# A change to a kernel

A Trainium2 kernel in Tile for eight cores. Each change is traced through the code before it is run; then its result is given, and at the end why.

## The inputs

From the reference program:

~~~python
D_MODEL = 1024
BATCH = 1
SEQ = 1024
DEPTH = 2
CHUNK = 64
HEAD_DIM = 64
N_HEADS = D_MODEL // HEAD_DIM
A_BLOCK = 128
A_GROUP_CH = 128
A_WIDTH = D_MODEL
A_GROUPS = A_WIDTH // A_GROUP_CH
B_HEADS = N_HEADS
IDX_HEADS = 8
IDX_DIM = 64
TOPK_MAX = 256
Q_BLOCK = 128
C_HEADS = N_HEADS
C_KV_HEADS = N_HEADS // 8
WINDOW = 128
WINDOW_CHUNKS = WINDOW // CHUNK
N_BUCKETS = 32
MAX_DISTANCE = 128
D_FF = 4 * D_MODEL
EPS = 1e-6
N_EVEN = (DEPTH + 1) // 2
N_ODD = DEPTH // 2
EVEN_IN_WIDTHS = (A_WIDTH, A_WIDTH, B_HEADS * HEAD_DIM, HEAD_DIM, HEAD_DIM,
                  IDX_HEADS * IDX_DIM, IDX_DIM, IDX_HEADS)
EVEN_OUT_WIDTH = A_WIDTH + B_HEADS * HEAD_DIM
ODD_IN_WIDTH = C_HEADS * HEAD_DIM + 2 * C_KV_HEADS * HEAD_DIM
kernel_name = "hybrid_streaming_gmlp_dsa_swa_block"
_drawn_inputs = setup_float32
def setup_float32(seed: int = 0) -> dict:
    key = jax.random.key(0)
    ks = jax.random.split(key, 16)
    f32 = jnp.float32
    nrm = lambda k, shape, scale: jax.random.normal(k, shape, f32) * scale
    return {
        "x": nrm(ks[0], (BATCH, SEQ, D_MODEL), 1.0),
        "rel_bias": nrm(ks[1], (N_BUCKETS, N_HEADS), 0.5),
        "norm_g": 1.0 + nrm(ks[2], (DEPTH, 4, D_MODEL), 0.05),
        "ffn_w1": nrm(ks[3], (DEPTH, D_MODEL, D_FF), D_MODEL ** -0.5),
        "ffn_w2": nrm(ks[4], (DEPTH, D_FF, D_MODEL), D_FF ** -0.5),
        "ab_w_in": nrm(ks[5], (N_EVEN, D_MODEL, sum(EVEN_IN_WIDTHS)), D_MODEL ** -0.5),
        "ab_w_out": nrm(ks[6], (N_EVEN, EVEN_OUT_WIDTH, D_MODEL), EVEN_OUT_WIDTH ** -0.5),
        "a_w_s": nrm(ks[7], (N_EVEN, A_GROUPS, A_BLOCK, A_BLOCK), A_BLOCK ** -0.5),
        "a_b_s": 1.0 + nrm(ks[8], (N_EVEN, A_GROUPS, A_BLOCK), 0.01),
        "a_ln_g": 1.0 + nrm(ks[9], (N_EVEN, A_WIDTH), 0.05),
        "a_ln_b": nrm(ks[10], (N_EVEN, A_WIDTH), 0.02),
        "c_w_in": nrm(ks[11], (N_ODD, D_MODEL, ODD_IN_WIDTH), D_MODEL ** -0.5),
        "c_w_out": nrm(ks[12], (N_ODD, C_HEADS * HEAD_DIM, D_MODEL), (C_HEADS * HEAD_DIM) ** -0.5),
        "c_sinks": nrm(ks[13], (N_ODD, C_HEADS), 1.0),
    }
def setup_float32(seed=0):
    import zlib
    import numpy as np
    out = dict(_drawn_inputs(seed))
    spreads = {}
    factors = {}
    for name, (base, spread) in spreads.items():
        noise = np.random.default_rng([zlib.crc32(name.encode()), seed]).standard_normal(out[name].shape)
        drawn = base * np.exp(spread * noise) if base else spread * noise
        out[name] = __import__('jax').numpy.asarray(drawn.astype(out[name].dtype))
    for name, factor in factors.items():
        out[name] = (out[name] * factor).astype(out[name].dtype)
    return out
def setup_inputs():
    return {k: jnp.asarray(v).astype(jnp.bfloat16) for k, v in setup_float32(0).items()}
~~~

## The kernel

This version passes the check below. Parts that the changes do not touch are left out, as marked.

~~~python
import math
from contextlib import ExitStack
import ml_dtypes
import numpy as np
import concourse.bass as bass
from concourse import mybir
from concourse.libnrt import PhysicalAddress
from concourse.replica_groups import get_dma_mask_from_physical, logical_to_physical_core_id
BF = mybir.dt.bfloat16
F32 = mybir.dt.float32
ACT = mybir.ActivationFunctionType
ALU = mybir.AluOpType
AX = mybir.AxisListType
NEG = -30000.0
NEG2 = -65536.0
BIG = -1.0e30
EPS = 1e-6
NIT = 8
DEPTH_DMA = 3
GATE = 4
RG = [list(range(8))]
def input_shard_spec():
    return {"x": (None, ("core_a", "core_b", "hbm"), None)}
def _bucket_onehot():
    rel = np.arange(-255, 128)
    n = np.abs(rel)
    nf = np.maximum(n, 1).astype(np.float32)
    large = 8 + (np.log(nf / np.float32(8)) / np.float32(math.log(16.0)) * np.float32(8)).astype(np.int32)
    large = np.minimum(large, 15)
    b = np.where(rel > 0, 16, 0) + np.where(n < 8, n, large)
    oh = np.zeros((32, 384), np.float32)
    oh[b, np.arange(383)] = 1.0
    oh[15, :383] -= 1.0
    return oh.astype(ml_dtypes.bfloat16)
def kernel(tc, ins, outs):
    nc = tc.nc
    out = outs[0]
    bf = lambda a: np.ascontiguousarray(a).astype(ml_dtypes.bfloat16)
    SYNC = mybir.DependencyInfo(mybir.DependencyClass.Sync, mybir.DependencyReason.DATA)
    c_id = nc.inline_tensor(bf(np.concatenate([np.eye(128), np.eye(128)[::-1]], axis=1)), name="c_id")
# ... lines 41 to 54 left out
    vec_d = nc.dram_tensor("vec_d", [16, 384], BF)
    x = ins["x"]
    kpn = lambda w: w.rearrange("(k p) n -> p k n", p=128)
    w3 = kpn(ins["ab_w_in"][0])
    wo3 = kpn(ins["ab_w_out"][0])
# ... lines 60 to 62 left out
    ET = mybir.EngineType
# ... lines 64 to 66 left out
    with es, tc.manual_schedule(engines={ET.PE, ET.Activation, ET.DVE, ET.Pool, ET.SP}):
        pool = lambda name, bufs=1, st=es, **k: st.enter_context(tc.sbuf_pool(name=name, bufs=bufs, **k))
        cp = pool("const")
        ap = pool("act")
        wr = pool("wring", 6)
        psB = es.enter_context(tc.psum_pool(name="psB", bufs=2))
        psC = es.enter_context(tc.psum_pool(name="psC", bufs=2))
        pss = ExitStack()
        es.enter_context(pss)
        psA = pss.enter_context(tc.psum_pool(name="psA", bufs=2))
        ep = pool("early", 1, early)
        rings = [wr] * 6
        state = {"n": 0}
        wdmas = []
        def big():
            return psA.tile([128, 1024], F32, name="big")
        def bank(dt=F32):
            return psB.tile([128, 512 if dt == F32 else 1024], dt, name="bank" + ("f" if dt == F32 else "b"), tag="bank")
        def psmall(dt):
            return psC.tile([128, 1024], dt, name="smallb", tag="small")
        def small():
            return psC.tile([128, 512], F32, name="small", tag="small")
        def wdma(o, i):
            d = nc.sync.dma_start(out=o, in_=i)
            if len(wdmas) >= DEPTH_DMA:
                tc.add_manual_dep(d.ins, wdmas[-DEPTH_DMA].ins.name, SYNC, reason="weight load pacing")
            if state.get("after"):
                state["after"][1] -= 1
                tc.add_manual_dep(d.ins, state["after"][0].ins.name, SYNC, reason="exchange first")
                if not state["after"][1]:
                    state["after"] = None
            wdmas.append(d)
        def load_w(src):
            t = rings[state["n"] % len(rings)].tile([128, 8, 1024], BF, name="w")
            state["n"] += 1
            for k in range(0, 8, 2):
                wdma(t[:, k:k + 2, :], src[:, k:k + 2, :])
            return t
        xt = ap.tile([128, 1024], BF, name="xt")
        nc.sync.dma_start(out=xt[:], in_=x[0])
        mhalf = cp.tile([128, 1], F32, name="mhalf")
        nc.vector.memset(mhalf[:], -0.5)
        junkV = cp.tile([128, 1024], BF, name="junkV")
        heat = cp.tile([128, 256], BF, name="heat")
        nc.vector.memset(heat[:], 0.5)
        warm = cp.tile([128, 1], F32, name="warm")
        nc.scalar.activation(warm[:], mhalf[:], ACT.Gelu)
        ngr = ep.tile([64, 128], BF, name="ngr")
        nc.scalar.dma_start(out=ngr[:], in_=ng.rearrange("l i (k p) -> (l i k) p", p=128))
        rows = cp.tile([4, 1024], BF, name="rows")
        idf = cp.tile([128, 256], BF, name="idf")
        nc.sync.dma_start(out=idf[:], in_=c_id[:, :])
        ident, flip = idf[:, 0:128], idf[:, 128:256]
        widx = ep.tile([128, 8, 712], BF, name="widx", tag="widx")
# ... lines 121 to 124 left out
        onesf = cp.tile([128, 128], F32, name="onesf")
        nc.vector.memset(onesf[:], 1.0)
        mine = ep.tile([128, 322], BF, name="mine")
        nc.vector.memset(mine[:, 320:322], 1.0)
        adm = ep.tile([128, 1024], BF, name="adm")
        nc.vector.memset(adm[:, 896:1024], 0.0)
        nc.vector.memset(adm[0:64, 960:1024], BIG)
        NPW = 4 * NIT + 2
        NPX = NPW + 3
        bnd = ep.tile([128, 3], F32, name="bnd")
        nc.gpsimd.memset(bnd[:, 0:2], 768.0)
        nc.gpsimd.memset(bnd[:, 2:3], 512.0)
        pwt = ep.tile([128, NPX], F32, name="pwt")
        nc.gpsimd.dma_start(out=pwt[:], in_=c_pw[0:1, :].to_broadcast([128, NPX]))
        oh = ep.tile([32, 384], BF, name="oh")
        nc.gpsimd.dma_start(out=oh[:], in_=c_oh[:, :])
        rb = ep.tile([32, 16], BF, name="rb")
        nc.gpsimd.dma_start(out=rb[:], in_=ins["rel_bias"][:, :])
        selt = cp.tile([8, 8, 128], BF, name="selt")
        nc.gpsimd.dma_start(out=selt[:], in_=c_sel.rearrange("a (b c) -> a b c", b=8))
        skb = cp.tile([128, 2, 16], BF, name="skb")
        xg = ExitStack()
        G = ep.tile([128, 15, 322], BF, name="G")
        nc.vector.memset(G[:, 0:7, :], 0.0)
        cc = xg.enter_context(tc.collective(replica_groups=RG, shared_outs=[G[:, 7:15, :]], sems=1))
        junkA = cp.tile([128, 1024], BF, name="junkA")
        def col(name, bufs=2, n=1):
            return cp.tile([128, n], F32, name=name, bufs=bufs)
        def rpow(v):
            r = col("rpow", 3)
            nc.gpsimd.tensor_tensor(out=r[:], in0=v, in1=mhalf[:], op=ALU.pow)
            return r
        def meansq(src, name):
            s = col(name)
            n = src.shape[1]
            nc.scalar.activation(junkA[:, 0:n], src, ACT.Square, scale=1.0 / 32.0, accum_out=s[:])
            return s
        def row_scale(r, p):
            dg = ap.tile([128, 128], F32, name="dg")
            nc.vector.tensor_scalar(out=dg[:], in0=ident, scalar1=r[:], scalar2=None, op0=ALU.mult)
            nc.tensor.matmul(p[:, 0:128], lhsT=onesf[:], rhs=dg[:], start=True, stop=True)
            return p
        def keep_warm(n):
            p = bank()
            for _ in range(n):
                nc.tensor.matmul(p[:, 0:256], lhsT=heat[:, 0:128], rhs=heat[:], start=True, stop=True)
        keep_warm(12)
        ms = meansq(xt[:], "msx")
        vv = col("vv")
        nc.vector.tensor_scalar(out=vv[:], in0=ms[:], scalar1=EPS, scalar2=None, op0=ALU.add)
        gpb = bank(BF)
        nc.tensor.transpose(gpb[:, 0:64], ngr[:], ident[0:64, 0:64])
        gT = cp.tile([128, 64], F32, name="gT")
        nc.vector.tensor_copy(gT[:], gpb[:, 0:64])
        gcol = lambda l, i: gT[:, (l * 4 + i) * 8:(l * 4 + i) * 8 + 8]
        def transpose_half(src, n):
            t = bank(BF)
            for k in range(4):
                nc.tensor.transpose(t[:, k * 128:(k + 1) * 128], src[:, n * 512 + k * 128:n * 512 + (k + 1) * 128], ident)
            return t
        xT = ap.tile([128, 8, 128], BF, name="xT", bufs=2)
        tt = []
        for ks, t in ((range(4), bank(BF)), (range(4, 6), psA.tile([128, 1024], BF, name="ta", tag="big")), (range(6, 8), psA.tile([128, 1024], BF, name="ta", tag="big"))):
            for i_, k in enumerate(ks):
                nc.tensor.transpose(t[:, i_ * 128:(i_ + 1) * 128], xt[:, k * 128:(k + 1) * 128], ident)
            tt.append((ks[0], len(ks), t[:, 0:len(ks) * 128].rearrange("p (k q) -> p k q", q=128)))
        pw_ = small()
        for _ in range(5):
            nc.tensor.matmul(pw_[:, 0:256], lhsT=heat[:, 0:128], rhs=heat[:], start=True, stop=True)
        for k0, nk, t3 in tt:
            if k0 == 6:
                for i_ in range(nk):
                    nc.scalar.activation(xT[:, k0 + i_, :], t3[:, i_, :], ACT.Copy, scale=gcol(0, 0)[:, k0 + i_:k0 + i_ + 1])
            else:
                nc.vector.tensor_tensor(out=xT[:, k0:k0 + nk, :], in0=t3, in1=gcol(0, 0)[:, k0:k0 + nk].unsqueeze(2).to_broadcast([128, nk, 128]), op=ALU.mult)
        r0 = rpow(vv[:])
        pk = small()
        for ks, which, half in ((ks, w_, h_) for ks in (range(4), range(4, 8)) for w_ in range(2) for h_ in range(2)):
# ... lines 203 to 210 left out
        vec = ep.tile([16, 384], BF, name="vec")
        nc.scalar.copy(vec[:], vps[0:16, 0:384])
        rB = ep.tile([128, 128], F32, name="rB0")
# ... lines 214 to 220 left out
        sent = cp.tile([128, 2], F32, name="sent")
        state["after"] = [nc.gpsimd.memset(sent[:, 0:1], 0.0), DEPTH_DMA]
        iqT = ep.tile([128, 4, 128], BF, name="iqT")
        ps = small()
        for k in range(8):
            nc.tensor.matmul(ps[:, 0:8], lhsT=xT[:, k, :], rhs=widx[:, k, 704:712], start=k == 0, stop=k == 7)
        iw = ep.tile([128, 8], F32, name="iw")
        nc.vector.tensor_copy(iw[:], ps[:, 0:8])
        diag = ep.tile([128, 8, 128], BF, name="diag")
        for hh in range(8):
            nc.vector.tensor_scalar(out=diag[:, hh, :], in0=ident, scalar1=iw[:, hh:hh + 1], scalar2=None, op0=ALU.mult)
        gB = {}
        def spread(j, n, p):
            nc.tensor.matmul(p, lhsT=selt[0:4, j, :], rhs=rows[:, n * 512:(n + 1) * 512], start=True, stop=True)
        def gains(j, new):
            ps = [new(), new()]
            gB[j] = cp.tile([128, 1024], BF, name="gB", bufs=2)
            for n in range(2):
                spread(j, n, ps[n][:])
            for n in range(2):
                nc.scalar.copy(gB[j][:, n * 512:(n + 1) * 512], ps[n][:])
# ... lines 242 to 252 left out
        hmt = cp.tile([128, 64], BF, name="hmt")
        nc.sync.dma_start(out=hmt[:], in_=c_hm[0:1, bass.ds(pid * 64, 64)].to_broadcast([128, 64]))
        tc.add_manual_dep(d_.ins, state["after"][0].ins.name, SYNC, reason="exchange first")
        wq_v = load_w(w3[:, :, 1024:2048])
        D = {}
        D["gm"] = gm = ep.tile([128, 5, 1024], BF, name="gm", tag="widx")
# ... lines 259 to 263 left out
        Bt = cp.tile([128, 16, 256], BF, name="Bt")
        nc.sync.dma_start(out=Bt[:], in_=bass.AP(tensor=vec_d[:, :].tensor, offset=0, ap=[[1, 128], [384, 16], [1, 256]]))
        pidv = nc.vector.partition_id()
        ikT = ep.tile([128, 8, 128], BF, name="ikT")
        nc.vector.tensor_copy(ikT[:], G[:, bass.ds(pidv, 8), 128:256])
        xnT = ap.tile([128, 8, 128], BF, name="xT", bufs=2)
        nc.gpsimd.tensor_tensor(out=xnT[:], in0=xT[:], in1=rB[:].unsqueeze(1).to_broadcast([128, 8, 128]), op=ALU.mult)
        wsr = ep.tile([128, 8, 128], BF, name="wsr")
        nc.gpsimd.dma_start(out=wsr[:], in_=ins["a_w_s"][0].rearrange("g t s -> t g s"))
        bsr = ep.tile([8, 128], BF, name="bsr")
# ... lines 274 to 277 left out
        kT = ap.tile([128, 2, 8, 128], BF, name="kT")
# ... lines 279 to 282 left out
        Vx = ap.tile([128, 8, 65], BF, name="Vx")
        nc.gpsimd.tensor_copy(Vx[:], G[:, bass.ds(pidg, 8), 256:321])
        scp = [psA.tile([128, 512], F32, name="scp", tag="big") for _ in range(2)]
        rlt = {}
        mn2 = ep.tile([128, 2], F32, name="mn2")
        mx2 = ep.tile([128, 2], F32, name="mx2")
        mn, mx = (ep.tile([128, 1], F32, name=n_) for n_ in ("mn", "mx"))
        sc = ep.tile([128, 1024], BF, name="sc")
        def iqk(st):
            n, hp = st // 4, st % 4
            rls = rlt[st] = ep.tile([128, 1024], BF, name="rl", bufs=4)
            bs = [bank(), bank()] if st % 2 == 0 else [small(), small()]
            for e in range(2):
                nc.tensor.matmul(bs[e][:], lhsT=iqT[e * 64:e * 64 + 64, hp, :], rhs=ikT[e * 64:e * 64 + 64, n * 4:n * 4 + 4, :], start=True, stop=True)
            nc.scalar.activation(rls[:, 0:512], bs[0][:], ACT.Relu)
            if st in (5, 6):
                nc.scalar.activation(rls[:, 512:1024], bs[1][:], ACT.Relu)
            else:
                nc.vector.tensor_scalar(out=rls[:, 512:1024], in0=bs[1][:], scalar1=0.0, scalar2=None, op0=ALU.max)
        def iacc(st):
            n, hp = st // 4, st % 4
            for e in range(2):
                hh = hp * 2 + e
                nc.tensor.matmul(scp[n][:], lhsT=diag[:, hh, :], rhs=rlt[st][:, e * 512:(e + 1) * 512], start=hh == 0, stop=hh == 7)
        def bracket(n):
            sl = slice(n * 512, (n + 1) * 512)
            nc.vector.tensor_reduce(out=mn2[:, n:n + 1], in_=scp[n][:], axis=AX.X, op=ALU.min)
            nc.vector.tensor_tensor_reduce(out=sc[:, sl], in0=scp[n][:], in1=adm[:, sl], scale=1.0, scalar=-3.0e38, op0=ALU.add, op1=ALU.max, accum_out=mx2[:, n:n + 1])
# ... lines 311 to 318 left out
        wsT = ep.tile([128, 8, 128], BF, name="wsT")
# ... lines 320 to 326 left out
        wd, ab = (ep.tile([128, 1], F32, name=n_) for n_ in ("wd", "ab"))
# ... lines 328 to 333 left out
        sp = ep.tile([128, NPW], F32, name="sp")
        nc.vector.tensor_scalar(out=sp[:], in0=pwt[:, 0:NPW], scalar1=wd[:], scalar2=None, op0=ALU.mult)
        spn = lambda it: sp[:, NIT + 3 * it:min(NIT + 3 * it + 3, NPW)]
        lohi = ep.tile([128, 2], F32, name="lohi")
        lo, hi = lohi[:, 0:1], lohi[:, 1:2]
        def halves():
            return [psA.tile([128, 512], F32, name="half", tag="big") for _ in range(2)]
        def proj(wt, p):
            for n in range(2):
                for k in range(8):
                    nc.tensor.matmul(p[n][:], lhsT=xnT[:, k, :], rhs=wt[:, k, n * 512:(n + 1) * 512], start=k == 0, stop=k == 7)
            return p
        vs = ep.tile([128, 6], F32, name="vs")
        vg = ep.tile([128, 1024], F32, name="vg", tag="f4")
        def f_v(n):
            if n == 0:
                D["vp"] = proj(wq_v, [small(), small()])
            sl = slice(n * 512, (n + 1) * 512)
            nc.scalar.activation(vg[:, sl], D["vp"][n][:], ACT.Gelu, accum_out=vs[:, n:n + 1])
# ... lines 353 to 365 left out
        def f_vh(n):
            sl = slice(n * 512, (n + 1) * 512)
            nc.scalar.activation(D["vh"][:, sl], vg[:, sl], ACT.Identity, scale=D["rv"][:], bias=vs[:, 5:6])
            for i_, op in ((0, ALU.mult), (1, ALU.add)):
                nc.gpsimd.tensor_tensor(out=D["vh"][:, sl], in0=D["vh"][:, sl], in1=D["gm"][:, i_, sl], op=op)
        def f_u(n):
            sl = slice(n * 512, (n + 1) * 512)
            nc.scalar.activation(D["ug"][:, sl], D["up"][n][:], ACT.Gelu)
        qT = ap.tile([128, 8, 128], BF, name="qT", tag="qT")
        qps = []
        def f_um(n):
            D["up"] = proj(wq_u, halves())
        def f_qm(m2):
            keep_warm(8 if m2 == 0 else 2)
            ps = small()
            qps.append(ps)
            for m in range(4):
                c0 = (m2 * 4 + m) * 128
                for k in range(8):
                    nc.tensor.matmul(ps[:, m * 128:(m + 1) * 128], lhsT=wq_q[:, k, c0:c0 + 128], rhs=xnT[:, k, :], start=k == 0, stop=k == 7)
        def f_q(n):
            nc.scalar.activation(qT[:, n * 4:n * 4 + 4, :], qps[n][:].rearrange("p (m q) -> p m q", m=4), ACT.Copy, scale=0.125)
        def f_svm(n):
            D["svp"] = svp = halves()
            for n in range(2):
                nc.tensor.matmul(svp[n][:], lhsT=bsr[:], rhs=selt[0:8, n * 4:n * 4 + 4, :], start=True, stop=False)
                for g in range(4):
                    c0 = (n * 4 + g) * 128
                    nc.tensor.matmul(svp[n][:, g * 128:(g + 1) * 128], lhsT=wsT[:, n * 4 + g, :], rhs=D["vh"][:, c0:c0 + 128], start=False, stop=g == 3)
        def f_sv(n):
            sl = slice(n * 512, (n + 1) * 512)
            nc.scalar.copy(D["sv"][:, sl], D["svp"][n][:])
            nc.gpsimd.tensor_tensor(out=D["sv"][:, sl], in0=D["sv"][:, sl], in1=D["ug"][:, sl], op=ALU.mult)
        aTt = ap.tile([128, 8, 128], BF, name="xT", bufs=2)
        def f_aT(n):
            t = transpose_half(D["sv"], n)
            nc.scalar.copy(aTt[:, n * 4:n * 4 + 4, :], t[:, 0:512].rearrange("p (k q) -> p k q", k=4))
        map_ = []
        def f_mixa(n, ks):
            if ks[0] == 0:
                map_.append(small())
            for k in ks:
                nc.tensor.matmul(map_[n][:], lhsT=aTt[:, k, :], rhs=wo_a[:, k, n * 512:(n + 1) * 512], start=k == 0, stop=k == 7)
        wo_a = load_w(wo3[:, 0:8, :])
        wo_b = load_w(wo3[:, 8:16, :])
        fills = [[(f_v, 0), (f_um, 0)], [(f_v, 1), (f_v2, 0)], [(f_v2, 1)], [(f_vh, 0)], [(f_vh, 1), (f_qm, 0)], [(f_u, 0), (f_u, 1), (f_svm, 0), (f_qm, 1)], [(f_q, 0), (f_sv, 0)], [(f_sv, 1)]]
        for it in range(NIT):
            s = sp[:, it:it + 1]
            last = it == NIT - 1
            cc_ = col("cc_", 2, 3)
            nc.scalar.activation(junkA[:], sc[:], ACT.Sign, bias=tt_[:, 2:3], scale=-1.0, accum_out=cc_[:, 2:3])
            for e in range(2):
                nc.vector.tensor_scalar(out=junkV[:], in0=sc[:], scalar1=tt_[:, e:e + 1], scalar2=None, op0=ALU.is_lt, op1=ALU.add, accum_out=cc_[:, e:e + 1])
            w_ = 2 if last else 3
            bb_, ee, dd = col("bb_", 2, 3), col("ee", 2, 3), col("dd")
            nc.vector.tensor_scalar(out=bb_[:, 0:w_], in0=spn(it + 1), scalar1=tt_[:, 0:1], scalar2=None, op0=ALU.add)
            nc.vector.scalar_tensor_tensor(out=ee[:], in0=cc_[:], scalar=1.0, in1=bnd[:], op0=ALU.mult, op1=ALU.is_le, accum_out=dd[:])
            tt_ = lohi if last else col("tt_", 2, 3)
            nc.vector.scalar_tensor_tensor(out=tt_[:], in0=s.to_broadcast([128, w_]), scalar=dd[:], in1=bb_[:, 0:w_], op0=ALU.mult, op1=ALU.add)
            for f, n in fills[it]:
                f(n)
        Lt, mlt = {}, {}
        def dsa_qk(hh):
            L = Lt[hh] = big()
            for n in range(2):
                nc.tensor.matmul(L[:, n * 512:(n + 1) * 512], lhsT=qT[:, hh // 2, :], rhs=kT[:, hh % 2, n * 4:n * 4 + 4, :], start=True, stop=n == 0)
            nc.tensor.matmul(L[:, 768:1024], lhsT=flip, rhs=Bt[:, hh, :], start=False, stop=True)
        nsel = ep.tile([128, 1], F32, name="nsel")
        nc.scalar.activation(junkA[:], sc[:], ACT.Sign, bias=hi, scale=-1.0, accum_out=nsel[:])
        f_q(1)
        f_aT(0)
        f_aT(1)
        dsa_qk(0)
        dsa_qk(1)
        nc.scalar.activation(warm[:], mhalf[:], ACT.Exp)
        f_mixa(0, range(8))
        f_mixa(1, range(8))
        mixa = ap.tile([128, 1024], BF, name="mixa", tag="mixa")
        nc.scalar.copy(mixa[:, 0:512], map_[0][:])
        aa = ep.tile([128, 1024], BF, name="rl", bufs=4)
        nc.vector.tensor_scalar(out=aa[:], in0=sc[:], scalar1=hi, scalar2=NEG2, op0=ALU.is_lt, op1=ALU.mult)
        bb = ep.tile([128, 1024], BF, name="rl", bufs=4)
        nc.vector.tensor_scalar(out=bb[:], in0=sc[:], scalar1=lo, scalar2=NEG2, op0=ALU.is_lt, op1=ALU.mult)
        kk = ep.tile([128, 1], F32, name="kk")
        nc.vector.tensor_scalar(out=kk[:], in0=nsel[:], scalar1=-0.5 * NEG2, scalar2=(256 - 512 + 0.25) * -NEG2, op0=ALU.mult, op1=ALU.add)
        pf = ep.tile([128, 1024], BF, name="rl", bufs=4)
        nc.vector.tensor_tensor_scan(out=pf[:], data0=aa[:], data1=bb[:], initial=kk[:], op0=ALU.add, op1=ALU.subtract)
        madd = ap.tile([128, 1024], BF, name="madd", tag="madd")
        nc.vector.tensor_tensor(out=madd[:], in0=pf[:], in1=bb[:], op=ALU.min)
        nc.vector.tensor_tensor(out=madd[:], in0=madd[:], in1=aa[:], op=ALU.max)
        sink = cp.tile([128, 16], F32, name="sink")
        nc.gpsimd.tensor_sub(sink[:], skb[:, 0, :], skb[:, 1, :])
        nsink = cp.tile([128, 16], F32, name="nsink")
# ... lines 459 to 464 left out
        bo = ap.tile([128, 1024], BF, name="bo")
        bT = ap.tile([128, 8, 128], BF, name="xT", bufs=2)
        Pt, PTt = {}, {}
        def dsa_ml(hh):
            ml = at.tile([128, 1024], F32, name="ml")
            nmx = col("nmx", 4)
            nc.vector.tensor_tensor_reduce(out=ml[:], in0=Lt[hh][:], in1=madd[:], scale=-1.0, scalar=3.0e38, op0=ALU.add, op1=ALU.min, accum_out=nmx[:])
            mlt[hh] = (ml, nmx)
        def dsa_exp(hh):
            ml, nmx = mlt[hh]
            P = Pt[hh] = at.tile([128, 1024], BF, name="P")
            nc.scalar.activation(P[:], ml[:], ACT.Exp, bias=nmx[:], scale=-1.0)
        def dsa_t(hh):
            tp = bank(BF)
            for b in range(8):
                nc.tensor.transpose(tp[:, b * 128:(b + 1) * 128], Pt[hh][:, b * 128:(b + 1) * 128], ident)
            PT = PTt[hh] = at.tile([128, 1024], BF, name="PT")
            if hh % 2 == 0 and hh < 14:
                nc.scalar.copy(PT[:], tp[:])
            else:
                nc.vector.tensor_copy(PT[:], tp[:])
        ovs = {}
        def dsa_pv(hh):
            hq, j = hh // 4, hh % 4
            if j == 0:
                ovs[hq] = small()
            ov = ovs[hq]
            for b in range(8):
                nc.tensor.matmul(ov[:, j * 65:j * 65 + 65], lhsT=PTt[hh][:, b * 128:(b + 1) * 128], rhs=Vx[:, b, :], start=b == 0, stop=b == 7)
            if j == 3:
                o3 = ov[:, 0:260].rearrange("p (j d) -> p j d", j=4)
                rc = col("rc", 2, 4)
                nc.vector.reciprocal(rc[:].unsqueeze(2), o3[:, :, 64:65])
                nc.vector.tensor_tensor(out=bo[:, hq * 256:(hq + 1) * 256].rearrange("p (j d) -> p j d", j=4), in0=o3[:, :, 0:64], in1=rc[:].unsqueeze(2).to_broadcast([128, 4, 64]), op=ALU.mult)
        def dsa_bT(hq):
            tb = bank(BF)
            for k in range(2):
                nc.tensor.transpose(tb[:, k * 128:(k + 1) * 128], bo[:, hq * 256 + k * 128:hq * 256 + (k + 1) * 128], ident)
            nc.scalar.copy(bT[:, hq * 2:hq * 2 + 2, :], tb[:, 0:256].rearrange("p (k q) -> p k q", k=2))
        mp = []
        def wo_b_part(n, ks):
            if ks[0] == 0:
                mp.append(psA.tile([128, 512], F32, name="mph", tag="big"))
                nc.tensor.matmul(mp[n][:], lhsT=ident, rhs=mixa[:, n * 512:(n + 1) * 512], start=True, stop=False)
            for k in ks:
                nc.tensor.matmul(mp[n][:], lhsT=bT[:, k, :], rhs=wo_b[:, k, n * 512:(n + 1) * 512], start=False, stop=k == 7)
        for hh in range(2):
            dsa_ml(hh)
            dsa_exp(hh)
        for hh in range(16):
# ... lines 515 to 520 left out
            if hh < 14:
                dsa_exp(hh + 2)
            if hh % 4 == 3 and hh > 4:
                dsa_bT(hh // 4 - 1)
            if hh == 14:
# ... lines 526 to 539 left out
        attn.close()
        lp = pool("late", 1, es, reuse_waits="tile")
        def post(ps_, gb, extra, fill=None, warm_n=12):
            tg = lp.tile([128, 1024], F32, name="tg", tag="f4", bufs=2)
            a = meansq(ps_[0][:], "pA")
            b = meansq(ps_[1][:], "pB")
            def gain(n):
                sl = slice(n * 512, (n + 1) * 512)
                nc.vector.tensor_tensor(out=tg[:, sl], in0=ps_[n][:], in1=gb[:, sl], op=ALU.mult)
            gain(0)
            vv = col("vv")
            nc.vector.scalar_tensor_tensor(out=vv[:], in0=a[:], scalar=extra, in1=b[:], op0=ALU.add, op1=ALU.add)
            r = rpow(vv[:])
            gain(1)
            if fill:
                fill()
            keep_warm(warm_n)
            return tg, r
        def residual_T(tg, r, h, g, early_ms=False):
            xb = ap.tile([128, 1024], BF, name="xbf")
            dst = ap.tile([128, 8, 128], BF, name="xT", bufs=2)
            tt = []
            ms = lambda: (meansq(xb[:, 0:512], "mA"), meansq(xb[:, 512:1024], "mB"))
            for n in range(2):
                sl = slice(n * 512, (n + 1) * 512)
                nc.vector.scalar_tensor_tensor(out=xb[:, sl], in0=tg[:, sl], scalar=r[:], in1=h[:, sl], op0=ALU.mult, op1=ALU.add)
                for m in range(2):
                    t = (bank if n == 0 else psmall)(BF)
                    ks = [4 * n + 2 * m, 4 * n + 2 * m + 1]
                    for i_, k in enumerate(ks):
                        nc.tensor.transpose(t[:, i_ * 128:(i_ + 1) * 128], xb[:, k * 128:(k + 1) * 128], ident)
                    tt.append((t, ks))
            me = col("me")
            def mean():
                a, b = ms()
                return lambda: nc.vector.scalar_tensor_tensor(out=me[:], in0=a[:], scalar=EPS, in1=b[:], op0=ALU.add, op1=ALU.add)
            if early_ms:
                fin = mean()
            for t, ks in tt:
                if ks[0] == 4 and early_ms:
                    fin()
                nk = len(ks)
                t3 = t[:, 0:nk * 128].rearrange("p (k q) -> p k q", k=nk)
                if ks[0] in (0, 4) and not early_ms:
                    for i_, k in enumerate(ks):
                        nc.scalar.activation(dst[:, k, :], t3[:, i_, :], ACT.Copy, scale=g[:, k:k + 1])
                else:
                    nc.vector.tensor_tensor(out=dst[:, ks[0]:ks[0] + nk, :], in0=t3, in1=g[:, ks[0]:ks[0] + nk].unsqueeze(2).to_broadcast([128, nk, 128]), op=ALU.mult)
            if not early_ms:
                mean()()
            h2 = ap.tile([128, 1024], F32, name="h", bufs=2)
            return h2, dst, me
        def residual(h2, tg, r, h):
            nc.vector.scalar_tensor_tensor(out=h2[:], in0=tg[:], scalar=r[:], in1=h[:], op0=ALU.mult, op1=ALU.add)
        def ffn(xT, w1, w2, side=()):
            fp = [small(), small()]
            hts = {}
            def up(j, parts=(range(8),)):
                b_ = bank()
                for ks, m in ((ks, m) for ks in parts for m in range(4)):
                    c0 = (j % 2) * 512 + m * 128
                    for k in ks:
                        nc.tensor.matmul(b_[:, m * 128:(m + 1) * 128], lhsT=w1[j // 2][:, k, c0:c0 + 128], rhs=xT[:, k, :], start=k == 0 and (m == 0 or len(parts) == 1), stop=k == 7, skip_group_check=len(parts) > 1)
                rl = lp.tile([128, 512], F32, name="frl", tag="f4", bufs=2)
                nc.vector.tensor_scalar(out=rl[:], in0=b_[:], scalar1=0.0, scalar2=None, op0=ALU.max)
                hT = hts[j] = lp.tile([128, 516], BF, name="hT", tag="b2", bufs=6)
                nc.scalar.activation(hT[:, 0:512], rl[:], ACT.Square)
            def down(j):
                for n in range(2):
                    for m in range(4):
                        kt = j * 4 + m
                        nc.tensor.matmul(fp[n][:], lhsT=hts[j][:, m * 128:(m + 1) * 128], rhs=w2[kt // 8][:, kt % 8, n * 512:(n + 1) * 512], start=kt == 0, stop=kt == 31)
            up(0, (range(4), range(4, 8)))
            for j in range(8):
                if j < 7:
                    up(j + 1)
                if j < len(side):
                    side[j]()
                down(j)
            return fp
        def ffn_weights(l):
            w1, w2 = [], []
            for j in range(4):
                w1.append(load_w(kpn(ins["ffn_w1"][l])[:, :, j * 1024:(j + 1) * 1024]))
                w2.append(load_w(kpn(ins["ffn_w2"][l])[:, j * 8:(j + 1) * 8, :]))
            return w1, w2
        def ffn_eps(me):
            e4 = col("e4")
            nc.vector.scalar_tensor_tensor(out=e4[:], in0=me[:], scalar=EPS, in1=me[:], op0=ALU.mult, op1=ALU.mult)
            return e4
        tg, r = post(mp, gB[0], EPS, lambda: gains(1, small))
        pss.close()
        psD = es.enter_context(tc.psum_pool(name="psD", bufs=4, reuse_waits="tile"))
        one = lambda: psD.tile([128, 512], F32, name="one")
        w1, w2 = ffn_weights(0)
        h, xT, me = residual_T(tg, r, xt, gcol(0, 2))
        residual(h, tg, r, xt)
        e4 = ffn_eps(me)
        Bc = lp.tile([128, 16, 128], BF, name="Bc")
        nc.gpsimd.tensor_copy(Bc[0:64, :, :], Bt[0:64, :, 128:256])
        nc.gpsimd.tensor_copy(Bc[64:128, :, 0:64], Bt[64:128, :, 128:192])
        nc.gpsimd.tensor_tensor(out=Bc[64:128, :, 64:128], in0=Bt[64:128, :, 64:128], in1=hmt[64:128, :].unsqueeze(1).to_broadcast([64, 16, 64]), op=ALU.add)
        mine2 = lp.tile([128, 258], BF, name="mine2")
        v3 = mine2[:, 128:258].rearrange("p (j d) -> p j d", j=2)
        nc.gpsimd.memset(v3[:, :, 64:65], 1.0)
        G2 = lp.tile([128, 9, 258], BF, name="G2")
        nc.gpsimd.memset(G2[:, 0, :], 0.0)
        fp = ffn(xT, w1, w2)
        wk = ap.tile([128, 8, 128], BF, name="wk", tag="madd")
        wdma(wk[:], c3[:, :, 1024:1152])
        wv = ap.tile([128, 8, 128], BF, name="wv", tag="mixa")
        wdma(wv[:], c3[:, :, 1152:1280])
        wcq = load_w(c3[:, :, 0:1024])
        wco = load_w(co3)
        late_w = len(wdmas)
        w1, w2 = ffn_weights(1)
        late_pieces = wdmas[late_w:]
        cc = xg.enter_context(tc.collective(replica_groups=RG, shared_outs=[G2[:, 1:9, :]], sems=1))
        Ls = []
        def bias_logits():
            for g in range(4):
                Ls.append(one())
                nc.tensor.matmul(Ls[g][:], lhsT=flip, rhs=Bc[:, (g // 2) * 8 + g % 2:(g // 2) * 8 + 8:2, :], start=True, stop=True)
        tg, r = post(fp, gB[1], e4[:], bias_logits, 9)
        hp_ = h
        h, xT, me = residual_T(tg, r, hp_, gcol(1, 0), True)
        r2 = rpow(me[:])
        pk = small()
        for ks in (range(4), range(4, 8)):
            for k in ks:
                nc.tensor.matmul(pk[:, 0:128], lhsT=wk[:, k, :], rhs=xT[:, k, :], start=k == 0, stop=k == 7, skip_group_check=True)
            for k in ks:
                nc.tensor.matmul(pk[:, 128:256], lhsT=xT[:, k, :], rhs=wv[:, k, :], start=False, stop=k == 7, skip_group_check=True)
        qT2 = ap.tile([128, 8, 128], BF, name="qT2", tag="qT")
        def q_proj(kv, ps):
            for m in range(4):
                for k in range(8):
                    nc.tensor.matmul(ps[:, m * 128:(m + 1) * 128], lhsT=wcq[:, k, (kv * 4 + m) * 128:(kv * 4 + m + 1) * 128], rhs=xT[:, k, :], start=k == 0, stop=k == 7)
        def q_evac(kv, ps):
            nc.vector.scalar_tensor_tensor(out=qT2[:, kv * 4:kv * 4 + 4, :], in0=ps[:].rearrange("p (m q) -> p m q", m=4), scalar=0.125, in1=rB[:].unsqueeze(1).to_broadcast([128, 4, 128]), op0=ALU.mult, op1=ALU.mult)
        pq = [small(), bank()]
        rps = row_scale(r2, pq[1])
        q_proj(0, pq[0])
        rB = lp.tile([128, 128], F32, name="rB")
        nc.vector.tensor_copy(rB[:], rps[:, 0:128])
        nc.scalar.activation(v3[:, :, 0:64], pk[:, 128:256].rearrange("p (j d) -> p j d", j=2), ACT.Copy, scale=r2[:])
        m3 = mine2[:, 0:128].rearrange("p (j c) -> p j c", j=2)
        for kv in range(2):
            for half in range(2):
                mlast = nc.vector.tensor_tensor(out=m3[half * 64:half * 64 + 64, kv, :], in0=pk[kv * 64:kv * 64 + 64, 64:128], in1=rB[kv * 64:kv * 64 + 64, 64:128], op=ALU.mult)
        (recv,) = cc.sems
        inc = cc.remote_dma_broadcast_einops(G2[:, 1:9, :], mine2[:], remote_sem=recv, repeat="R p f -> S p R f")
        cc.wait_inc(recv, inc, acquire=[G2[:, 1:9, :]])
        xg.close()
        mlast = nc.gpsimd.memset(sent[:, 1:2], 0.0)
        for d in late_pieces[GATE:GATE + DEPTH_DMA]:
            tc.add_manual_dep(d.ins, mlast.ins.name, SYNC, reason="exchange first")
        pq[1] = bank()
        q_proj(1, pq[1])
        kdA = lp.tile([128, 2, 128], BF, name="kdA")
        kdB = lp.tile([128, 2, 128], BF, name="kdB")
        for kv in range(2):
            for half in range(2):
                nc.vector.tensor_tensor(out=kdA[half * 64:half * 64 + 64, kv, 0:64], in0=pk[kv * 64:kv * 64 + 64, 0:64], in1=rB[kv * 64:kv * 64 + 64, 0:64], op=ALU.mult)
        q_evac(0, pq[0])
        nc.gpsimd.tensor_copy(kdB[:, :, 0:64], kdA[:, :, 0:64])
        nc.gpsimd.tensor_copy(kdB[:, :, 64:128], m3)
        Va = lp.tile([128, 130], BF, name="Va")
        nc.gpsimd.tensor_copy(Va[0:64, :], mine2[0:64, 128:258])
        def swa_qk(kv, c, kk_):
            for j in range(4):
                for par in range(2):
                    o = par * 64
                    nc.tensor.matmul(Ls[kv * 2 + par][c * 64:c * 64 + 64, j * 128:(j + 1) * 128], lhsT=qT2[o:o + 64, kv * 4 + j, c * 64:c * 64 + 64], rhs=kk_[o:o + 64, kv, :], start=False, stop=True, skip_group_check=True)
        swa_qk(0, 1, kdB)
        nc.vector.tensor_copy(kdA[:, :, 64:128], G2[:, bass.ds(pidv, 1), 0:128].rearrange("p a (j c) -> p (a j) c", j=2))
        nc.gpsimd.tensor_copy(Va[64:128, :], G2[64:128, bass.ds(pidg, 1), 128:258].rearrange("p a c -> p (a c)"))
        q_evac(1, pq[1])
        swa_qk(0, 0, kdA)
        gains(2, small)
        swa_qk(1, 1, kdB)
        swa_qk(1, 0, kdA)
        keep_warm(10)
        bo2 = ap.tile([128, 1024], BF, name="bo")
        b4 = bo2[:].rearrange("p (h d) -> p h d", d=64)
        skp, nskp = (t[:].rearrange("p (v j a) -> p v a j", v=2, a=2) for t in (sink, nsink))
        L3 = [L[:].rearrange("p (j c) -> p j c", j=4) for L in Ls]
        pes, PTs, oo, sbs = {}, {}, {}, {}
        def swa_max(g):
            kv, par = g // 2, g % 2
            mx4 = col("mx4", 4, 4)
            nc.vector.tensor_reduce(out=mx4[:], in_=L3[g], axis=AX.X, op=ALU.max)
            pe = pes[g] = lp.tile([128, 516], BF, name="pe", tag="b2", bufs=6)
            nm, sd = col("nm", 4, 4), col("sd", 4, 4)
            nc.vector.scalar_tensor_tensor(out=nm[:], in0=mx4[:], scalar=-1.0, in1=nskp[:, kv, par], op0=ALU.mult, op1=ALU.min)
            nc.vector.tensor_tensor(out=sd[:], in0=skp[:, kv, par], in1=nm[:], op=ALU.add)
            sbs[g] = (nm, sd)
        def swa_exp(g):
            pe = pes[g]
            nm, sd = sbs[g]
            for j in range(4):
                nc.scalar.activation(pe[:, j * 128:(j + 1) * 128], L3[g][:, j, :], ACT.Exp, bias=nm[:, j:j + 1])
            nc.scalar.activation(pe[:, 512:516], sd[:], ACT.Exp)
        def swa_t(g):
            tp = bank(BF)
            for j in range(4 if g else 0):
                nc.tensor.transpose(tp[:, 512 + j * 128:640 + j * 128], ident, ident)
            for j in range(4):
                nc.tensor.transpose(tp[:, j * 128:(j + 1) * 128], pes[g][:, j * 128:(j + 1) * 128], ident)
            PT = PTs[g] = lp.tile([128, 516], BF, name="PT2", tag="b2", bufs=6)
            if g == 0:
                nc.vector.tensor_copy(PT[:, 0:512], tp[:, 0:512])
            else:
                nc.scalar.copy(PT[:, 0:512], tp[:, 0:512])
        def swa_pv(g):
            kv, PT = g // 2, PTs[g]
            ov = oo[g] = small() if g < 2 else one()
            for j in range(4):
                c0 = j * 128
                nc.tensor.matmul(ov[0:64, j * 65:(j + 1) * 65], lhsT=PT[:, c0:c0 + 64], rhs=Va[:, kv * 65:kv * 65 + 65], start=True, stop=True)
                nc.tensor.matmul(ov[64:128, j * 65:(j + 1) * 65], lhsT=PT[:, c0 + 64:c0 + 128], rhs=mine2[:, 128 + kv * 65:193 + kv * 65], start=True, stop=True)
        def swa_o(g):
            kv, par = g // 2, g % 2
            o3 = oo[g][:, 0:260].rearrange("p (j d) -> p j d", j=4)
            den = col("den", 2, 4)
            nc.vector.tensor_tensor(out=den[:].unsqueeze(2), in0=o3[:, :, 64:65], in1=pes[g][:, 512:516].unsqueeze(2), op=ALU.add)
            nc.vector.reciprocal(den[:], den[:])
            nc.vector.tensor_tensor(out=b4[:, kv * 8 + par:kv * 8 + 8:2, :], in0=o3[:, :, 0:64], in1=den[:].unsqueeze(2).to_broadcast([128, 4, 64]), op=ALU.mult)
        bT = ap.tile([128, 8, 128], BF, name="xT", bufs=2)
        def swa_bT(kv):
            t = transpose_half(bo2[:], kv)
            t3 = t[:, 0:512].rearrange("p (k q) -> p k q", k=4)
            if kv == 0:
                nc.scalar.copy(bT[:, 0:4, :], t3)
            else:
                nc.vector.tensor_copy(bT[:, 4:8, :], t3)
        for g in range(3):
            swa_max(g)
        swa_exp(0)
        swa_exp(1)
        swa_t(0)
        swa_max(3)
        swa_t(1)
        swa_pv(0)
        swa_exp(2)
        swa_o(0)
        swa_pv(1)
        swa_exp(3)
        swa_t(2)
        swa_o(1)
        swa_t(3)
        swa_bT(0)
        swa_pv(2)
        swa_o(2)
        swa_pv(3)
        mp = [one(), one()]
        def wo_part(kv, n):
            for k in range(kv * 4, kv * 4 + 4):
                nc.tensor.matmul(mp[n][:], lhsT=bT[:, k, :], rhs=wco[:, k, n * 512:(n + 1) * 512], start=k == 0, stop=k == 7)
        swa_o(3)
        wo_part(0, 0)
        swa_bT(1)
        residual(h, tg, r, hp_)
        wo_part(0, 1)
        wo_part(1, 0)
        wo_part(1, 1)
        tg, r = post(mp, gB[2], EPS, lambda: gains(3, one))
        hp_ = h
        h, xT, me = residual_T(tg, r, hp_, gcol(1, 2))
        residual(h, tg, r, hp_)
        e4 = ffn_eps(me)
        fp = ffn(xT, w1, w2)
        every = wr.tile([128, 8, 1024], BF, name="w")
        nc.gpsimd.memset(every[:], 0.0)
        o3 = out[0].rearrange("(r p) f -> p r f", p=128)
        with tc.collective(replica_groups=RG, shared_outs=[every[:]], sems=2) as cc:
            tg, r = post(fp, gB[3], e4[:])
            ho = ap.tile([128, 1024], BF, name="xbf")
            for n in range(2):
                sl = slice(n * 512, (n + 1) * 512)
                nc.vector.scalar_tensor_tensor(out=ho[:, sl], in0=tg[:, sl], scalar=r[:], in1=h[:, sl], op0=ALU.mult, op1=ALU.add)
            for arm in tc.SwitchCoreId([ET.Pool], n=128):
                rank = arm.logical % 8
                phys = lambda r_: logical_to_physical_core_id(arm.logical - rank + r_, arm.node_id_4)
                to = PhysicalAddress.from_phys(phys(0), node_id=arm.node_id_4)
                masks = [get_dma_mask_from_physical(phys(r_), phys(0)) for r_ in range(1, 8)]
# ... lines 826 to 829 left out
                else:
                    cc.wait_entry_barrier(synchronizes=[every[:]])
                    for n in range(2):
                        cc.wait_inc(cc.sems[n], sum(bin(m).count("1") for m in masks), acquire=[every[:, :, n * 512:(n + 1) * 512]])
        nc.sync.dma_start(out=o3[:, 0, :], in_=ho[:])
        for n in range(2):
            sl = slice(n * 512, (n + 1) * 512)
            nc.sync.dma_start(out=o3[:, 1:8, sl], in_=every[:, 1:8, sl])
~~~

## The check

Each version is built for the chip and then run in the instruction-level simulator with its race detector on. The run must end, and the outputs must be finite and agree with the reference within bounds. A version can fail by a data race, a semaphore race, a deadlock, NaN or inf, wrong values, a read of memory that it has not written, or a refusal by the build. The simulator fills memory that was never written with NaN and refuses most reads of bytes that still belong to an earlier tile. Tile gives a tile its slot at its first write; tiles of one tag take their slots in the order in which the code first writes them, while other ready work may be reordered; a deadlock over slots is found when the kernel is built.

## Change 1, to the kernel above

~~~diff
--- before.py
+++ after.py
@@ -17,7 +17,7 @@
 EPS = 1e-6
 NIT = 8
 DEPTH_DMA = 3
-GATE = 4
+GATE = 3
 RG = [list(range(8))]
 def input_shard_spec():
     return {"x": (None, ("core_a", "core_b", "hbm"), None)}
@@ -580,7 +580,7 @@
                     fin()
                 nk = len(ks)
                 t3 = t[:, 0:nk * 128].rearrange("p (k q) -> p k q", k=nk)
-                if ks[0] in (0, 4) and not early_ms:
+                if ks[0] == 6 and early_ms or ks[0] in (0, 4) and not early_ms:
                     for i_, k in enumerate(ks):
                         nc.scalar.activation(dst[:, k, :], t3[:, i_, :], ACT.Copy, scale=g[:, k:k + 1])
                 else:
@@ -660,29 +660,35 @@
             for g in range(4):
                 Ls.append(one())
                 nc.tensor.matmul(Ls[g][:], lhsT=flip, rhs=Bc[:, (g // 2) * 8 + g % 2:(g // 2) * 8 + 8:2, :], start=True, stop=True)
-        tg, r = post(fp, gB[1], e4[:], bias_logits, 9)
+        tg, r = post(fp, gB[1], e4[:], lambda: (gains(2, bank), bias_logits()), 5)
         hp_ = h
         h, xT, me = residual_T(tg, r, hp_, gcol(1, 0), True)
         r2 = rpow(me[:])
-        pk = small()
-        for ks in (range(4), range(4, 8)):
+        pk, pv_ = small(), bank()
+        def kv_k(ks):
             for k in ks:
-                nc.tensor.matmul(pk[:, 0:128], lhsT=wk[:, k, :], rhs=xT[:, k, :], start=k == 0, stop=k == 7, skip_group_check=True)
+                nc.tensor.matmul(pk[:, 0:128], lhsT=wk[:, k, :], rhs=xT[:, k, :], start=k == 0, stop=k == 7)
+        def kv_v(ks):
             for k in ks:
-                nc.tensor.matmul(pk[:, 128:256], lhsT=xT[:, k, :], rhs=wv[:, k, :], start=False, stop=k == 7, skip_group_check=True)
+                nc.tensor.matmul(pv_[:, 0:128], lhsT=xT[:, k, :], rhs=wv[:, k, :], start=k == 0, stop=k == 7)
+        kv_k(range(4))
+        kv_v(range(4))
+        kv_k(range(4, 8))
         qT2 = ap.tile([128, 8, 128], BF, name="qT2", tag="qT")
-        def q_proj(kv, ps):
-            for m in range(4):
+        def q_proj(kv, ps, ms=range(4)):
+            for i_, m in enumerate(ms):
                 for k in range(8):
-                    nc.tensor.matmul(ps[:, m * 128:(m + 1) * 128], lhsT=wcq[:, k, (kv * 4 + m) * 128:(kv * 4 + m + 1) * 128], rhs=xT[:, k, :], start=k == 0, stop=k == 7)
-        def q_evac(kv, ps):
-            nc.vector.scalar_tensor_tensor(out=qT2[:, kv * 4:kv * 4 + 4, :], in0=ps[:].rearrange("p (m q) -> p m q", m=4), scalar=0.125, in1=rB[:].unsqueeze(1).to_broadcast([128, 4, 128]), op0=ALU.mult, op1=ALU.mult)
+                    nc.tensor.matmul(ps[:, i_ * 128:(i_ + 1) * 128], lhsT=wcq[:, k, (kv * 4 + m) * 128:(kv * 4 + m + 1) * 128], rhs=xT[:, k, :], start=k == 0, stop=k == 7)
+        def q_evac(kv, ps, ms=range(4)):
+            n, m0 = len(ms), kv * 4 + ms[0]
+            nc.vector.scalar_tensor_tensor(out=qT2[:, m0:m0 + n, :], in0=ps[:, 0:n * 128].rearrange("p (m q) -> p m q", m=n), scalar=0.125, in1=rB[:].unsqueeze(1).to_broadcast([128, n, 128]), op0=ALU.mult, op1=ALU.mult)
         pq = [small(), bank()]
         rps = row_scale(r2, pq[1])
+        kv_v(range(4, 8))
         q_proj(0, pq[0])
         rB = lp.tile([128, 128], F32, name="rB")
         nc.vector.tensor_copy(rB[:], rps[:, 0:128])
-        nc.scalar.activation(v3[:, :, 0:64], pk[:, 128:256].rearrange("p (j d) -> p j d", j=2), ACT.Copy, scale=r2[:])
+        nc.scalar.activation(v3[:, :, 0:64], pv_[:, 0:128].rearrange("p (j d) -> p j d", j=2), ACT.Copy, scale=r2[:])
         m3 = mine2[:, 0:128].rearrange("p (j c) -> p j c", j=2)
         for kv in range(2):
             for half in range(2):
@@ -694,8 +700,8 @@
         mlast = nc.gpsimd.memset(sent[:, 1:2], 0.0)
         for d in late_pieces[GATE:GATE + DEPTH_DMA]:
             tc.add_manual_dep(d.ins, mlast.ins.name, SYNC, reason="exchange first")
-        pq[1] = bank()
-        q_proj(1, pq[1])
+        pq1 = [bank(), bank()]
+        q_proj(1, pq1[0], range(2))
         kdA = lp.tile([128, 2, 128], BF, name="kdA")
         kdB = lp.tile([128, 2, 128], BF, name="kdB")
         for kv in range(2):
@@ -706,40 +712,41 @@
         nc.gpsimd.tensor_copy(kdB[:, :, 64:128], m3)
         Va = lp.tile([128, 130], BF, name="Va")
         nc.gpsimd.tensor_copy(Va[0:64, :], mine2[0:64, 128:258])
-        def swa_qk(kv, c, kk_):
-            for j in range(4):
+        def swa_qk(kv, c, kk_, js=range(4)):
+            for j in js:
                 for par in range(2):
                     o = par * 64
                     nc.tensor.matmul(Ls[kv * 2 + par][c * 64:c * 64 + 64, j * 128:(j + 1) * 128], lhsT=qT2[o:o + 64, kv * 4 + j, c * 64:c * 64 + 64], rhs=kk_[o:o + 64, kv, :], start=False, stop=True, skip_group_check=True)
         swa_qk(0, 1, kdB)
         nc.vector.tensor_copy(kdA[:, :, 64:128], G2[:, bass.ds(pidv, 1), 0:128].rearrange("p a (j c) -> p (a j) c", j=2))
         nc.gpsimd.tensor_copy(Va[64:128, :], G2[64:128, bass.ds(pidg, 1), 128:258].rearrange("p a c -> p (a c)"))
-        q_evac(1, pq[1])
+        q_evac(1, pq1[0], range(2))
         swa_qk(0, 0, kdA)
-        gains(2, small)
-        swa_qk(1, 1, kdB)
-        swa_qk(1, 0, kdA)
-        keep_warm(10)
+        q_proj(1, pq1[1], range(2, 4))
         bo2 = ap.tile([128, 1024], BF, name="bo")
         b4 = bo2[:].rearrange("p (h d) -> p h d", d=64)
         skp, nskp = (t[:].rearrange("p (v j a) -> p v a j", v=2, a=2) for t in (sink, nsink))
         L3 = [L[:].rearrange("p (j c) -> p j c", j=4) for L in Ls]
-        pes, PTs, oo, sbs = {}, {}, {}, {}
+        pes, PTs, oo, sbs, sdd, sde = {}, {}, {}, {}, {}, {}
         def swa_max(g):
             kv, par = g // 2, g % 2
             mx4 = col("mx4", 4, 4)
             nc.vector.tensor_reduce(out=mx4[:], in_=L3[g], axis=AX.X, op=ALU.max)
-            pe = pes[g] = lp.tile([128, 516], BF, name="pe", tag="b2", bufs=6)
-            nm, sd = col("nm", 4, 4), col("sd", 4, 4)
+            pes[g] = lp.tile([128, 516], BF, name="pe", tag="b2", bufs=6)
+            if par == 0:
+                sdd[kv] = col("sd", 2, 8)
+            nm, sd = col("nm", 4, 4), sdd[kv][:, par * 4:par * 4 + 4]
             nc.vector.scalar_tensor_tensor(out=nm[:], in0=mx4[:], scalar=-1.0, in1=nskp[:, kv, par], op0=ALU.mult, op1=ALU.min)
-            nc.vector.tensor_tensor(out=sd[:], in0=skp[:, kv, par], in1=nm[:], op=ALU.add)
-            sbs[g] = (nm, sd)
+            nc.vector.tensor_tensor(out=sd, in0=skp[:, kv, par], in1=nm[:], op=ALU.add)
+            sbs[g] = nm
         def swa_exp(g):
             pe = pes[g]
-            nm, sd = sbs[g]
+            nm = sbs[g]
             for j in range(4):
                 nc.scalar.activation(pe[:, j * 128:(j + 1) * 128], L3[g][:, j, :], ACT.Exp, bias=nm[:, j:j + 1])
-            nc.scalar.activation(pe[:, 512:516], sd[:], ACT.Exp)
+        def swa_sink(kv):
+            sde[kv] = col("sde", 2, 8)
+            nc.scalar.activation(sde[kv][:], sdd[kv][:], ACT.Exp)
         def swa_t(g):
             tp = bank(BF)
             for j in range(4 if g else 0):
@@ -747,7 +754,7 @@
             for j in range(4):
                 nc.tensor.transpose(tp[:, j * 128:(j + 1) * 128], pes[g][:, j * 128:(j + 1) * 128], ident)
             PT = PTs[g] = lp.tile([128, 516], BF, name="PT2", tag="b2", bufs=6)
-            if g == 0:
+            if g < 3:
                 nc.vector.tensor_copy(PT[:, 0:512], tp[:, 0:512])
             else:
                 nc.scalar.copy(PT[:, 0:512], tp[:, 0:512])
@@ -762,7 +769,7 @@
             kv, par = g // 2, g % 2
             o3 = oo[g][:, 0:260].rearrange("p (j d) -> p j d", j=4)
             den = col("den", 2, 4)
-            nc.vector.tensor_tensor(out=den[:].unsqueeze(2), in0=o3[:, :, 64:65], in1=pes[g][:, 512:516].unsqueeze(2), op=ALU.add)
+            nc.vector.tensor_tensor(out=den[:].unsqueeze(2), in0=o3[:, :, 64:65], in1=sde[kv][:, par * 4:par * 4 + 4].unsqueeze(2), op=ALU.add)
             nc.vector.reciprocal(den[:], den[:])
             nc.vector.tensor_tensor(out=b4[:, kv * 8 + par:kv * 8 + 8:2, :], in0=o3[:, :, 0:64], in1=den[:].unsqueeze(2).to_broadcast([128, 4, 64]), op=ALU.mult)
         bT = ap.tile([128, 8, 128], BF, name="xT", bufs=2)
@@ -773,31 +780,39 @@
                 nc.scalar.copy(bT[:, 0:4, :], t3)
             else:
                 nc.vector.tensor_copy(bT[:, 4:8, :], t3)
-        for g in range(3):
-            swa_max(g)
+        swa_max(0)
+        swa_max(1)
+        q_evac(1, pq1[1], range(2, 4))
+        for js in (range(2), range(2, 4)):
+            swa_qk(1, 1, kdB, js)
+            swa_qk(1, 0, kdA, js)
+        keep_warm(4)
+        swa_max(2)
         swa_exp(0)
         swa_exp(1)
+        swa_sink(0)
+        swa_exp(2)
         swa_t(0)
         swa_max(3)
+        swa_sink(1)
+        swa_exp(3)
+        swa_pv(0)
         swa_t(1)
-        swa_pv(0)
-        swa_exp(2)
+        swa_pv(1)
         swa_o(0)
-        swa_pv(1)
-        swa_exp(3)
         swa_t(2)
         swa_o(1)
+        swa_pv(2)
+        swa_bT(0)
+        swa_o(2)
         swa_t(3)
-        swa_bT(0)
-        swa_pv(2)
-        swa_o(2)
         swa_pv(3)
         mp = [one(), one()]
         def wo_part(kv, n):
             for k in range(kv * 4, kv * 4 + 4):
                 nc.tensor.matmul(mp[n][:], lhsT=bT[:, k, :], rhs=wco[:, k, n * 512:(n + 1) * 512], start=k == 0, stop=k == 7)
+        wo_part(0, 0)
         swa_o(3)
-        wo_part(0, 0)
         swa_bT(1)
         residual(h, tg, r, hp_)
         wo_part(0, 1)
~~~

### Trace

1. The hunks in order.
 - `GATE` 4→3: the extra dependency moves from `late_pieces[4:7]` to `[3:6]`.
 - `residual_T`: with `early_ms`, the `ks[0] == 6` piece goes to ACT.
 - `post(fp, …)`: its fill becomes `gains(2, bank)` plus `bias_logits`, and the warm count drops to 5.
 - K and V projections: V moves from `pk[:, 128:256]` to its own bank `pv_`.
 - `q_proj`/`q_evac`: gain `ms`; kv 1 is split over `pq1[0]` and `pq1[1]`.
 - `swa_qk`: gains `js`; `gains(2, small)` is removed.
 - Sink terms: move from `pe[:, 512:516]` to `sdd`/`sde` columns.
 - PT copies: g 1 and 2 move to DVE.
 - The swa order is rewritten, and `wo_part(0, 0)` precedes `swa_o(3)`.

2. Gate. Each `load_w` makes four pieces, so pieces 0–3 fill the first layer-1 tile. Pieces 3, 4 and 5 now wait for `mlast`; piece 6 waits for piece 3 through `wdmas[-DEPTH_DMA]`. Can the Pool side need piece 3? The exchange reads `mine2`, built from `wk`, `wv`, `r2` and `rB`; those loads and `wcq` are issued before `late_pieces` on SP. The first reader of the gated tile is the last `ffn`, after `mlast`. No cycle.

3. `residual_T`. The condition parses as `(ks==6 and early) or (ks in (0,4) and not early)`. The `tt` pieces are 0, 2, 4, 6. For the early call DVE takes 0, 2, 4 and ACT takes 6, one activation each for k=6 and 7, scale `g[:, k:k+1]`. Both `dst` columns are written. ACT runs the two Squares of `mean()` first; these need only `xb`. PSUM reads by ACT are legal.

4. `gains(2, bank)` in the fill. Are two banks free? The last users are the `up(6)` and `up(7)` outputs, each released by its DVE `max` into `frl`. The two spreads write one bank each, and ACT copies both into `gB[2]`. That tag has two buffers, so `gB[2]` takes the slot of `gB[0]`, whose readers were the two `gain` calls of the earlier `post`. `gB[1]` keeps the other slot while `gain(0)` and `gain(1)` read it. `keep_warm(5)` then waits for an ACT copy that depends only on the preceding spread and earlier work. `gB[3]` later replaces `gB[1]`, already read. `rows` was already used by the earlier gains; its loading is in left-out lines, and the selector contracts all four rows at every j.

5. K/V banks. The `small` slots hold the ks 4 and ks 6 transposes; `pk` takes one after its evacuation. `pv_` and `pq[1]` take the bank slots of ks 0 and ks 2, both read by DVE. `kv_k`: start at k=0, k=1–6 accumulate, stop at 7; `kv_v` the same in another bank. The Trainium skill's PSUM page says a start clears bits over the bank holding the output, on the 32-partition quadrants it writes, so a second group's start in the same bank and quadrants while the first is open would spoil the first. Here `row_scale` starts while `pv_` is open, but in `pq[1]`, a different live tile and so a different bank. `pv_` survives to k=7. The old `start=False` for V is correctly replaced by `k == 0`.

6. Readers of the moved V. `v3` is written from `pv_[:, 0:128]`, shape [128,2,64]; no later line reads `pk[:, 128:256]`. `m3` and `kdA` still read within `pk[:, 0:128]`.

7. Split query projection. `q_proj(1, pq1[0], range(2))` writes columns 0–255 from weight blocks 4 and 5. With `range(2, 4)`, `i_` gives 0 and 1, the blocks 6 and 7, again columns 0–255. `q_evac` with ms 2..3 sets m0 = 6, n = 2: `qT2[:, 6:8]`, with input `ps[:, 0:256]`. All eight blocks get written. `pq1[0]` and `pq1[1]` need the `pv_` and `rps` slots, released by the ACT `v3` copy and the DVE `rB` copy, both ahead of any wait on them.

8. Can PE and DVE lock there? PE: `swa_qk(0,1)`, `swa_qk(0,0)`, `q_proj` into `pq1[1]`, then `swa_qk(1,…)`. DVE: `kdA`, `q_evac(0)`, `kdA` remote half, first `q_evac(1)`, `swa_max(0)`, `swa_max(1)`, second `q_evac(1)`. `swa_max(0)` needs only kv 0 logits; the second evacuation needs the preceding PE projection; the `js` 2–3 matmuls then follow. `keep_warm(4)` needs a bank and gets `pq1[0]`'s. No cycle.

9. Logit accumulation. `bias_logits` sets all 512 columns on 128 partitions of each `Ls`. For kv 1, (c,j) goes over (1,0–1), (0,0–1), (1,2–3), (0,2–3), each once. Row tile `o` maps to `par`, which picks a separate bank, so row tiles 0 and 64 never share a bank; the PSUM page's collision between row tiles does not arise.

10. Sink columns. `sdd[kv]` is [128,8]; par 0 writes 0:4, par 1 writes 4:8. `swa_sink(0)` follows `swa_max(0)` and `(1)`; `swa_sink(1)` follows `(2)` and `(3)`. `swa_o` reads the matching four `sde` columns. Two buffers cover kv 0 and 1. The `pe` columns 512–515 are unwritten now; are they read? `swa_t` reads only 0–511, and the old denominator read was replaced. `mx4` and `nm` keep four buffers. SBUF does not grow.

11. Tag `b2`, six slots. First writes: pe0, pe1, pe2, PT0, pe3, PT1, then PT2, PT3. PT2 takes the slot of pe0, whose last reader is `swa_t(0)`; PT3 takes that of PT0, last read in `swa_pv(0)`. Both are earlier on PE.

12. Bank order: tp0, tp1, tp2, bT0, tp3, bT1. tp2 waits for the DVE PT0 copy, bT0 for PT1, tp3 for PT2, bT1 for the ACT copy of bT0. Each precedes its waiter and depends on earlier PE work. DVE runs PT0, `swa_max(3)`, PT1, `swa_o(0)`, PT2, `swa_o(1)`, `swa_o(2)`, `swa_o(3)`; PE runs t0, pv0, t1, pv1, t2, pv2, bT0, t3, pv3. `swa_o(1)` needs pv1 and `swa_sink(0)`; bT0 needs `swa_o(1)`. ACT runs exp0, exp1, sink0, exp2, sink1, exp3, bT0, PT3; sink1 needs `swa_max(3)`, which needs PT0, which needs exp0. Closed.

13. Remaining PSUM. `oo[0]`, `oo[1]` take the `small` slots of `pk` and `pq[0]`, read by then. The `one` slots pass Ls0→oo2, Ls1→oo3, Ls2→mp0, Ls3→mp1, each after its exp. `wo_part(0,0)` needs only `bT[:, 0:4]` from `swa_bT(0)`, so standing before `swa_o(3)` is sound. `gains(3, one)` later waits for oo2 and oo3, read by `swa_o`.

14. Weighing. No fault was found on the printed lines. The riskiest new access is the V group left open in `pv_` across another start; it closes because `pk, pv_ = small(), bank()` and `pq = [small(), bank()]` give separate live banks. The next is the sink read, closed by `swa_sink` standing after both `swa_max` calls of its kv. The forecast is that the version passes.

Verdict before the run: it passes the check (chance of passing: 90 in 100).

### Result

The version passed the check.

## Why change 1 passed

A near version read memory that it had not written, or went out of bounds:

~~~text
concourse.bass_interp.WorkerFailure: Worker process crashed during simulation: 1 (exit code 1), 2 (exit code 1), 3 (exit code 1), 4 (exit code 1), 5 (exit code 1), 6 (exit code 1), 7 (exit code 1), 8 (exit code 1)
Worker 1 raised RuntimeError: Attempt to read data for sbuf tensor qT2_1909 (id: 260) accessed memory that's potentially conflicting with
- qT_484 (line 374, id: 72)
(The other workers' errors are in this exception's `raised`, and on stderr.)
~~~

From that version to this one:

~~~diff
--- before.py
+++ after.py
@@ -724,8 +724,4 @@
         swa_qk(0, 0, kdA)
         q_proj(1, pq1[1], range(2, 4))
-        for js in (range(2), range(2, 4)):
-            swa_qk(1, 1, kdB, js)
-            swa_qk(1, 0, kdA, js)
-        keep_warm(4)
         bo2 = ap.tile([128, 1024], BF, name="bo")
         b4 = bo2[:].rearrange("p (h d) -> p h d", d=64)
@@ -788,4 +784,8 @@
         swa_max(1)
         q_evac(1, pq1[1], range(2, 4))
+        for js in (range(2), range(2, 4)):
+            swa_qk(1, 1, kdB, js)
+            swa_qk(1, 0, kdA, js)
+        keep_warm(4)
         swa_max(2)
         swa_exp(0)
~~~

The place where this version could most easily have broken is the second half of the kv 1 query. `q_evac(1, pq1[0], range(2))` writes blocks 4 and 5 of `qT2`; blocks 6 and 7 come only from `q_evac(1, pq1[1], range(2, 4))`. `swa_qk(1, …, js)` with `range(2, 4)` reads exactly those through `qT2[o:o + 64, kv * 4 + j, …]`. Here the `js` loop stands after that `q_evac`, so Tile sees a write followed by a read and makes PE wait for DVE.

The near version put the loop right after `q_proj(1, pq1[1], range(2, 4))`, ahead of the second evacuation. The reads of blocks 6 and 7 then had no earlier write to wait for. `qT2` and `qT` are both [128, 8, 128] under tag "qT" with one buffer, so those bytes still belonged to `qT`. The message names that pair, `qT2_1909` and `qT_484`; it does not name the block, which is likely 6. The starting kernel was protected by its whole `q_evac(1, pq[1])` ahead of both `swa_qk(1, …)` calls.

The deciding rule, refusal of bytes of an earlier tile, comes from the check and the message; the order comes from the code. On a chip the near version would likely use stale layer-0 queries and give wrong values (not run).

The trace in hindsight. The forecast was right. Steps 7 and 8 decided it: step 7 counts that all eight blocks of `qT2` are written, and step 8 puts the `js` 2–3 matmuls after the second evacuation. Neither mentions that `qT2` inherits the slot of `qT`, and step 14 ranks the open V group and the sink columns as riskiest, not this read. The pass settles the DVE and PE interleaving of steps 8 and 12 and the six `b2` slots of step 11. Step 4 rested partly on left-out lines for the loading of `rows`.

To carry over. When one evacuation is split into parts, check that each part's write stands in the code before every matmul that reads its blocks, above all where the destination reuses the slot of an earlier tile of the same tag.
